# A change to a kernel

A Trainium2 kernel in Tile. Each change is traced through the code before it is run; then its result is given, and at the end why.

## The inputs

From the reference program:

~~~python
D_MODEL = 1024
BATCH = 1
SEQ = 1024
DEPTH = 2
GRID_W = 64
NA_HEAD_DIM = 64
NA_WIDTH = D_MODEL // 2
NA_HEADS = NA_WIDTH // NA_HEAD_DIM
NA_WIN_R = 8
NA_WIN_C = 16
HY_WIDTH = D_MODEL // 2
HY_SHORT = 3
HY_EMB = 33
HY_FFN = 64
HY_TARGET = 1e-2
HY_FAST_PCT = 0.3
HY_SLOW_PCT = 1.5
SG_WIDTH = D_MODEL // 2
SG_GROUPS = 8
SG_CHUNK = 128
CV_WIDTH = D_MODEL // 2
CV_KERNEL = 31
MLP_HIDDEN = 4 * D_MODEL
N_EVEN = (DEPTH + 1) // 2
N_ODD = DEPTH // 2
EPS = 1e-6
kernel_name = 'hybrid_natten_hyena_gmlp_conformer_encoder'
_first_inputs = setup_inputs
_narrow_inputs = setup_inputs
~~~

The reference program's inputs, by name, type and shape:

~~~text
x: float32 [1, 1024, 1024]
norm_g: float32 [2, 2, 1024]
ev_w_in: float32 [1, 1024, 3072]
ev_rpb: float32 [1, 8, 15, 31]
hy_conv_w: float32 [1, 3, 1536]
hy_conv_b: float32 [1, 1536]
hy_w1: float32 [1, 33, 64]
hy_b1: float32 [1, 64]
hy_w2: float32 [1, 64, 64]
hy_b2: float32 [1, 64]
hy_w3: float32 [1, 64, 64]
hy_b3: float32 [1, 64]
hy_freq: float32 [1, 64]
hy_w_out: float32 [1, 64, 1024]
hy_skip: float32 [1, 512]
ev_w_out: float32 [1, 1024, 1024]
od_w_in: float32 [1, 1024, 2048]
sg_ln_g: float32 [1, 512]
sg_ln_b: float32 [1, 512]
sg_w: float32 [1, 8, 128, 128]
sg_b: float32 [1, 8, 128]
cv_dw_w: float32 [1, 31, 512]
cv_dw_b: float32 [1, 512]
cv_ln_g: float32 [1, 512]
cv_ln_b: float32 [1, 512]
od_w_out: float32 [1, 1024, 1024]
mlp_w1: float32 [2, 1024, 4096]
mlp_w2: float32 [2, 4096, 1024]
final_g: float32 [1024]
~~~

## The kernel

This version passes the check below. Parts that the changes do not touch are left out, as marked.

~~~python
import math
from itertools import chain
from contextlib import ExitStack
import numpy as np
import concourse.bass as bass
import concourse.tile as tile
from concourse import mybir
F32 = mybir.dt.float32
F32R = mybir.dt.float32r
AF = mybir.ActivationFunctionType
ALU = mybir.AluOpType
AX = mybir.AxisListType
PSUM = bass.MemoryType.PSUM
P = 128
D = 1024
T = 1024
HB = 512
EPS = 1e-6
# ... lines 19 to 22 left out
FWD_SPAN, FWD_LEAD = 50, 0
HEADS_SPAN, SPEC_LEAD = 50, 4
REST_SPAN = 36
CONV_SPAN, LEAD = 175, 11
TAP_SPAN = (34.0, 38.0, 38.0, 38.0)
# ... lines 28 to 33 stand in the diff
SPEC_POOL = (1, 0)
SGU_SIDE = (1, 4)
V_NG = 0
V_FG = 32
V_CW = 40
# ... lines 39 to 47 left out
class Builder:
    def __init__(self, ctx, tc, A, out):
        self.tc, self.nc, self.A, self.out = tc, tc.nc, A, out
# ... lines 51 to 53 left out
        self.sm = pool("sm", 4)
        self.wr = pool("wr", 2)
        self.wp = pool("wp", 2)
# ... lines 57 to 59 left out
        self.dr = pool("dr", 1, space=bass.MemoryType.DRAM)
# ... lines 61 to 68 left out
        self.panels = []
        self.pending = None
        self.tails, self.early = [], []
        self.wp2 = None
        self.limit, self.split_eng = 1 << 30, nc.gpsimd
        self.x0d = [self.dr.tile([P, 1024], F32, name=f"x0d{c}") for c in range(4)]
        self.w2d = [self.dr.tile([P, 1024], F32, name=f"w2d{c}") for c in range(4)]
        self.attd = [self.dr.tile([P, 1024], F32, name=f"attd{c}") for c in range(3)]
        self.ud = self.dr.tile([4, P, 2, HB], F32, name="ud")
# ... lines 78 to 90 stand in the diff
        return self.ps.tile([P, HB], F32, name="bank", tag="bank")
    def v(self, col, p=slice(0, P)):
        return self.vec[p, col:col + 1]
    def hi_lo(self, src, hi, lo, eng=None):
        self.nc.scalar.copy(out=hi, in_=src)
        (eng or self.nc.vector).tensor_tensor(out=lo, in0=src, in1=hi.bitcast(F32), op=ALU.subtract)
    def split4(self, src, tile=None):
        tile = tile or (lambda: self.t4(F32R))
        hi, lo = tile(), tile()
        self.hi_lo(src, hi, lo)
        return hi, lo
    def load_parts(self, src, raw, tile):
        t = raw()
        self.nc.sync.dma_start(out=t, in_=src)
        return self.split4(t, tile)
    def _load(self, i):
        if i < min(len(self.panels), self.limit) and i not in self.raw:
            r = self.wr.tile([P, 1024], F32, name="wraw", tag="wraw")
            self.nc.sync.dma_start(out=r, in_=self.panels[i])
            self.raw[i] = r
# ... lines 111 to 122 stand in the diff
    def panel(self, ahead=1):
        i = self.used
        self.used += 1
        for k in range(i, i + 1 + ahead):
# ... lines 127 to 138 stand in the diff
        r = self.sm.tile([P, 8], F32, name="is_r", tag="is_r")
        t = self.sm.tile([P, 8], F32, name="is_t", tag="is_t")
        nc.scalar.activation(out=s[:, :n], in_=var, func=AF.Sqrt)
        nc.vector.reciprocal(out=r[:, :n], in_=s[:, :n])
        nc.vector.tensor_tensor(out=t[:, :n], in0=r[:, :n], in1=r[:, :n], op=ALU.mult)
        nc.vector.tensor_tensor(out=t[:, :n], in0=t[:, :n], in1=var, op=ALU.mult)
        nc.vector.tensor_scalar(out=t[:, :n], in0=t[:, :n], scalar1=-0.5, scalar2=1.5,
                                op0=ALU.mult, op1=ALU.add)
        o = self.sm.tile([P, 8], F32, name="is_o", tag="is_o")
        nc.vector.tensor_tensor(out=o[:, :n], in0=r[:, :n], in1=t[:, :n], op=ALU.mult)
        return o
    def token_sums(self, acc, b=None, start=True, stop=True, n=8):
        b = self.bank() if b is None else b
        for j in range(n):
            self.nc.tensor.matmul(out=b[:, j:j + 1], lhsT=acc[:, j * P:(j + 1) * P], rhs=self.ones[:, 0:1],
                                  start=start and j == 0, stop=stop and j == n - 1)
        return b
    def spread_half(self, c):
        b = self.bank()
        for j in range(c.shape[1]):
            self.nc.tensor.matmul(out=b[:, j * P:(j + 1) * P], lhsT=c[:, j:j + 1].broadcast_to([P, P]),
                                  rhs=self.ident, start=True, stop=True)
        return b
# ... lines 162 to 166 left out
    def rstd(self, acc, n, got, o=None):
        b = self.token_sums(acc)
        var = self.sm.tile([P, 8], F32, name="var", tag="var")
        self.nc.vector.tensor_scalar(out=var, in0=b[:, 0:8], scalar1=1.0 / n, scalar2=EPS,
                                     op0=ALU.mult, op1=ALU.add)
        got.append(self.inv_sqrt(var, 8))
        yield
        got.append(self.spread(got[0], o))
        yield
# ... lines 176 to 188 stand in the diff
        if first:
            nc.scalar.activation(out=acc, in_=x, func=AF.Square)
        else:
            s = self.t4()
            nc.scalar.activation(out=s, in_=x, func=AF.Square)
            nc.vector.tensor_tensor(out=acc, in0=acc, in1=s, op=ALU.add)
    def scaled_parts(self, x, gcol):
        hi, lo = self.tp(), self.tp()
        self.nc.scalar.activation(out=hi, in_=x, func=AF.Identity, scale=self.v(gcol))
        self.nc.vector.scalar_tensor_tensor(out=lo, in0=x, scalar=self.v(gcol), in1=hi.bitcast(F32),
                                            op0=ALU.mult, op1=ALU.subtract)
        return hi, lo
    def scaled_input(self):
        nc = self.nc
        xg = []
        self.acc = acc = self.t4()
# ... lines 205 to 250 left out
    def filter_phase(self, st, fo, q):
# ... lines 252 to 254 left out
        res = []
# ... lines 256 to 272 left out
        for pan, cs, x in terms:
# ... lines 274 to 280 left out
    def filters(self, st):
# ... lines 282 to 296 left out
        for q in (0, 2, 1, 3):
# ... lines 298 to 301 left out
            pan = self.load_parts(self.A["dftf"][q], self.tx, lambda: self.tx(F32R))
# ... lines 303 to 308 left out
            for kc in range(2):
# ... lines 310 to 321 left out
                else:
                    def onto(x, op, flip=False):
# ... lines 324 to 335 left out
        var = self.sm.tile([P, 8], F32, name="var", tag="var")
# ... lines 337 to 368 left out
    def project(self, pan, act, evac, chunks=range(8)):
        for _ in self.project_steps(pan, act, evac, chunks):
            pass
    def project_steps(self, pan, act, evac, chunks=range(8)):
        chunks = list(chunks)
        bs = [self.bank(), self.bank()]
# ... lines 375 to 386 left out
    def two_panels(self, xg_steps, each=None):
        pans = [self.panel(1), self.panel(0)]
        banks = [[self.bank(), self.bank()] for _ in pans]
        c = 0
        for n, xg in enumerate(xg_steps):
            while c < len(xg):
                for pan, bs in zip(pans, banks):
                    s = slice(c * P, (c + 1) * P)
                    for h in range(2):
                        hs = slice(h * HB, (h + 1) * HB)
                        self.mm3(bs[h], (pan[0][:, s], pan[1][:, s]), (xg[c][0][:, hs], xg[c][1][:, hs]), c == 0, c == 7)
                c += 1
            if each is not None:
                each(n)
        self.early = banks
    def first_products(self):
        hid, got = self.filter_hidden(), {}
# ... lines 404 to 411 left out
        self.rb = self.rbp.tile([P, 1024], F32, name="rb")
        scales = self.rstd(self.acc, D, [], self.rb)
        banks = []
        for n, _ in enumerate(self.project_steps(self.panel(), got["xg"], lambda b, hs: banks.append(b))):
# ... lines 416 to 421 left out
    def panel_product(self, xg, evac):
        if self.early:
            for h, b in enumerate(self.early.pop(0)):
                evac(b, slice(h * HB, (h + 1) * HB))
        else:
            yield from self.project_steps(self.panel(), xg, evac)
    def hyena_in(self, c, xg):
        nc, rb = self.nc, self.rb
# ... lines 430 to 432 left out
            def evac(b, hs):
                nc.vector.tensor_tensor(out=p[:, hs], in0=b, in1=rb[:, hs], op=ALU.mult)
# ... lines 435 to 450 left out
        def tail():
            uv = u.rearrange("p (r q) -> p q r", q=4)
            for rc in range(2):
                b = self.bank()
                for q in range(4):
                    nc.tensor.transpose(out=b[:, q * P:(q + 1) * P],
                                        in_=uv[:, q, rc * P:(rc + 1) * P], identity=self.ident)
                t = self.t2()
                nc.scalar.copy(out=t, in_=b)
                nc.sync.dma_start(
                    out=self.ud[:, :, rc, c * P:(c + 1) * P].rearrange("q r c -> r q c"),
                    in_=t.rearrange("r (q c) -> r q c", q=4))
            nc.sync.dma_start(out=self.x0d[c], in_=ys[0])
            w2 = self.t4()
            nc.vector.scalar_tensor_tensor(out=w2, in0=u, scalar=self.v(V_SKIP + c), in1=ys[0],
                                           op0=ALU.mult, op1=ALU.mult)
            nc.sync.dma_start(out=self.w2d[c], in_=w2)
        self.tails.append(tail)
    def qkv(self, i, xg, res):
        nc, rb = self.nc, self.rb
# ... lines 471 to 480 left out
        res[i] = [(qk[hb], vs[hb]) for hb in range(2)]
# ... lines 482 to 485 left out
        sq, kh, kl = self.t4(F32R), self.t4(F32R), self.t4(F32R)
        nc.scalar.copy(out=sq[a], in_=q[a])
        nc.vector.tensor_tensor(out=sq[z], in0=q[a], in1=sq.bitcast(F32)[a], op=ALU.subtract)
        nc.scalar.copy(out=kh[a], in_=k[a])
# ... lines 490 to 509 left out
    def softmax(self, R, qk, edge, inner):
        nc = self.nc
        sq, kh, kl = qk
# ... lines 513 to 519 left out
        for lo, hi in pieces:
# ... lines 521 to 525 left out
            nc.vector.tensor_tensor_reduce(
                out=e[:, lo:hi], in0=b[:, :hi - lo], in1=tab[:, off + lo:off + hi],
                scale=-1.0, scalar=(3e38 if m is None else m), op0=ALU.add, op1=ALU.min, accum_out=m2)
            m = m2
        sm = self.sm.tile([P, 1], F32, name="sum", tag="sum")
# ... lines 531 to 538 left out
    def heads(self, i, forms, last):
        nc = self.nc
        o = self.t4()
        for hb in range(2):
            hd = 2 * i + hb
# ... lines 544 to 559 left out
    def values_product(self, i, hb, u, probs, vs, o):
# ... lines 561 to 566 left out
        first, last = min(j0 for _, j0, _ in probs), max(j0 + n for _, j0, n in probs)
        pts = []
        for jp in range(first, last, 2):
            b = self.bank()
            pt = self.t2(F32R), self.t2(F32R)
            lo, hi = 0, HB
            for jj in range(2):
                for r, (e, j0, n) in enumerate(probs):
# ... lines 575 to 581 left out
                    lo, hi = (lo + P, hi) if s.start == 0 else (lo, hi - P)
# ... lines 583 to 602 left out
    def conv_forward(self, us, res, kc):
        nc = self.nc
        re, im = slice(0, HB), slice(HB, 1024)
        load = lambda q: self.load_parts(self.ud[q].rearrange("r k c -> r (k c)"), lambda: self.tp(F32), self.tp)
        if not us:
            us += [load(0), load(1)]
        for q in range(4):
            if q % 2 == 0:
                pan = self.panel()
# ... lines 612 to 632 left out
    def conv_spectrum(self, res, z, other):
        nc = self.nc
        re, im = slice(0, HB), slice(HB, 1024)
        for kc in range(2):
# ... lines 637 to 656 left out
            parts = {k: self.split4(zz[k], self.tp) for k in (0, 3, 1, 2)}
            z.append([parts[k] for k in range(4)])
            yield 4.0
    def conv_inverse(self, z):
        nc = self.nc
        ve, po = nc.vector, nc.gpsimd
        hy = [self.t4() for _ in range(4)]
        x0, w2 = [], []
# ... lines 665 to 670 left out
        for q in range(4):
            pan = self.panel()
            for c in range(4):
                ob = self.bank()[:, :256]
                n = 0
                for kc in range(2):
                    for cs in range(2):
                        l = slice(cs * HB + c * P, cs * HB + (c + 1) * P)
                        r = slice(cs * HB + kc * 256, cs * HB + (kc + 1) * 256)
                        zt = z[kc][q]
                        self.mm3(ob, (zt[0][:, l], zt[1][:, l]), (pan[0][:, r], pan[1][:, r]), n == 0, n == 3)
                        n += 1
                t = self.t2()
                ve.scalar_tensor_tensor(out=t[:, :256], in0=ob, scalar=self.fscale[:, c:c + 1],
                                        in1=x0[c][:, q, :], op0=ALU.mult, op1=ALU.mult)
# ... lines 686 to 698 stand in the diff
        first = 0
        if last is not None:
            pans = [self.panel(), self.panel(0)]
            banks = [[self.bank(), self.bank()] for _ in range(4)]
            for c in range(4):
                for f in range(4):
                    s = slice(f % 2 * HB + c * P, f % 2 * HB + (c + 1) * P)
                    for h in range(2):
                        hs = slice(h * HB, (h + 1) * HB)
# ... lines 708 to 714 left out
        for pq in range(first, 4):
            pan = self.panel()
            for ff in range(2):
# ... lines 718 to 722 left out
                yield from self.project_steps((pan[0][:, ff * HB:], pan[1][:, ff * HB:]), act,
                                              lambda b, hs: add(f, b, hs), range(4))
                if last is not None:
                    last(f, xs[f])
    def attended(self):
        res = []
        for t in self.attd:
            x = self.t4()
            self.nc.sync.dma_start(out=x, in_=t)
# ... lines 732 to 780 stand in the diff
        def products():
            self.split_eng = self.nc.vector
            for c in range(4):
                yield from self.gate(c, xg, rb, gated)
            u = [None] * 4
            vp = [(self.tx(F32R), self.tx(F32R)) for _ in range(4)]
            ln = self.tx()
            self.nc.sync.dma_start(out=ln.rearrange("p (k c) -> p k c", k=2), in_=self.A["lnrow"])
            yield from self.units(xg, rc, u, vp, ln)
            yield from self.sgu(u, vp, res)
        def convolution():
            nc = self.nc
            ring = [self.t4() for _ in range(RING)]
            for c in range(4):
                yield from self.depthwise(gated, c, conv, ring)
                if c == 1:
                    total = self.t4()
                    nc.gpsimd.tensor_tensor(out=total, in0=conv[0], in1=conv[1], op=ALU.add)
                elif c == 2:
                    nc.gpsimd.tensor_tensor(out=total, in0=total, in1=conv[c], op=ALU.add)
# ... lines 801 to 809 stand in the diff
        def sig(b, hs):
            t = w[hs.start // HB]
            nc.vector.tensor_tensor(out=t, in0=b, in1=rb[:, hs], op=ALU.mult)
            nc.scalar.activation(out=t, in_=t, func=AF.Sigmoid)
            nc.vector.tensor_tensor(out=t, in0=t, in1=rb[:, hs], op=ALU.mult)
        yield from self.panel_product(xg, sig)
        a = self.t4()
        yield from self.panel_product(xg, lambda b, hs: nc.vector.tensor_tensor(
            out=a[:, hs], in0=b, in1=w[hs.start // HB], op=ALU.mult))
        gated.append(a)
    def units(self, xg, rc, u, vp, ln):
# ... lines 821 to 823 left out
        for which in (1, 0):
            bs = [self.bank() for _ in range(8)]
            for pc in range(4):
                pan = self.panel()
# ... lines 828 to 851 left out
    def depthwise(self, gated, c, conv, ring):
# ... lines 853 to 860 left out
        order = [15] + [j for j in range(31) if j != 15]
        side = order[1:1 + 2 * SIDE_TAPS[c]:2]
        main = [j for j in order if j not in side]
        done = 0
# ... lines 865 to 888 left out
    def sgu_norm(self, v, mv, ln, vp):
        nc = self.nc
        mean, var = (mv.rearrange("p (t k) -> p k t", k=2)[:, k, :] for k in range(2))
        ve = self.sm.tile([P, 8], F32, name="var", tag="var")
# ... lines 893 to 895 left out
        for t in range(8):
# ... lines 897 to 901 left out
            for gp in range(4):
                src = g.rearrange("p (g c) -> p g c", g=8)[:, 2 * gp:2 * gp + 2, :]
# ... lines 904 to 907 left out
    def sgu(self, u, vp, out):
        nc = self.nc
        pan = self.panel()
# ... lines 911 to 929 left out
        res = []
# ... lines 931 to 944 left out
    def conv_norm(self, conv, total, out):
# ... lines 946 to 951 left out
        for c in range(4):
# ... lines 953 to 956 left out
            if c == 0:
                acc = self.t4()
# ... lines 959 to 962 left out
        var = self.sm.tile([P, 8], F32, name="var", tag="var")
        nc.vector.tensor_scalar(out=var, in0=b[:, 0:8], scalar1=1.0 / 512, scalar2=EPS, op0=ALU.mult, op1=ALU.add)
        r = self.inv_sqrt(var, 8)
        yield 3.0
        rb = self.spread(r)
        yield 1.0
        res = []
        for c in range(4):
            nc.vector.tensor_tensor(out=conv[c], in0=conv[c], in1=rb, op=ALU.mult)
            nc.scalar.activation(out=conv[c], in_=conv[c], func=AF.Silu, scale=self.v(V_CG + c),
                                 bias=self.v(V_CLB + c))
# ... lines 974 to 1028 stand in the diff
        hyena = lambda c: [A["w_in0"][12 + 4 * part + c] for part in (1, 2, 0)]
        heads = lambda i: [A["w_in0"][4 * part + i] for part in range(3)]
        pn += hyena(0) + hyena(1) + heads(0) + hyena(2) + heads(1) + heads(2) + hyena(3) + heads(3)
        for q in range(4):
            pn.append(A["dftc"][q])
        for pq in range(4):
            pn.append(A["w_out0"][0, pq])
        for q in range(4):
# ... lines 1037 to 1043 stand in the diff
        for which in (1, 0):
            for pc in range(4):
                pn.append(A["w_in1t"][which, pc])
        pn.append(A["sgw"])
# ... lines 1048 to 1054 stand in the diff
                xg, st = self.first_products()
                weave(chain(self.hyena_in(0, xg), self.hyena_in(1, xg), self.qkv(0, xg, forms)), 64,
                      chain(self.filters(st), self.filter_spectrum()), FILT_SPAN, FILT_LEAD)
            with tc.tile_pool(name="ep", bufs=4) as self.epool, tc.tile_pool(name="bp", bufs=2) as self.bpool:
                weave(self.heads(0, forms, False), 24, chain(self.hyena_in(2, xg), self.qkv(1, xg, forms)), H0_SPAN, H0_LEAD)
                weave(self.heads(1, forms, False), 24, chain(self.qkv(2, xg, forms), self.hyena_in(3, xg)), H1_SPAN, H1_LEAD)
                res, z = [([None, None], [None, None]) for _ in range(2)], []
                us = []
                weave(self.heads(2, forms, False), 24, chain(self.qkv(3, xg, forms), self.conv_forward(us, res, 0)), FWD_SPAN, FWD_LEAD)
# ... lines 1064 to 1087 stand in the diff
def weave(a, na, b, nb, lead=0.0, whole=True):
    done, left = [-lead, 0.0], [a, b]
    while left[0] is not None or (whole and left[1] is not None):
        k = 0 if left[1] is None or (left[0] is not None and done[0] / na <= done[1] / nb) else 1
        try:
# ... lines 1093 to 1105 stand in the diff
def cols(v):
    v = np.asarray(v)
    return v.reshape(-1, P).T
def layouts(i):
    A = {}
    g = {k: np.asarray(v) for k, v in i.items()}
    f32 = np.float32
    A["xT"] = np.ascontiguousarray(g["x"][0].T.reshape(8, P, T).transpose(1, 0, 2))
# ... lines 1114 to 1124 left out
    for k, n in enumerate(("hy_b1", "hy_b2", "hy_b3", "hy_freq")):
# ... lines 1126 to 1128 left out
    A["ident"] = np.eye(P, dtype=f32)
    A["w_in0"] = panels_fm(g["ev_w_in"][0])
    A["w_in1"] = panels_fm(g["od_w_in"][0])
    w = g["od_w_in"][0][:, :1024].reshape(4, 2, P, 2, HB)
    A["w_in1t"] = np.ascontiguousarray(w.transpose(3, 0, 2, 1, 4)).reshape(2, 4, P, 1024)
# ... lines 1134 to 1142 stand in the diff
    A["fo"] = np.ascontiguousarray(np.concatenate([g["hy_w_out"][0]] * 2, 0))
    wf = np.zeros((P, 3, P), f32)
    for k, n in enumerate(("hy_w1", "hy_w2", "hy_w3")):
        m = g[n][0]
        r = m.shape[0]
        wf[:r, k, :64] = m
        wf[r:2 * r, k, 64:] = m
    A["wf"] = wf.reshape(P, 384)
    order = np.arange(T).reshape(256, 4).T.reshape(-1)
# ... lines 1152 to 1191 left out
def kernel(**inputs):
# ... lines 1193 to 1196 left out
    arrays, A = {}, {}
    for name, a in layouts(inputs).items():
        arrays[f"in_{name}_dram"] = a
        A[name] = nc.dram_tensor(f"in_{name}_dram", a.shape, mybir.dt.from_np(a.dtype), kind="ExternalInput").ap()
# ... lines 1201 to 1205 left out
    got = r.results[0]["out_0_dram"]
    return np.ascontiguousarray(got.transpose(2, 1, 0).reshape(1, T, D))
~~~

## The check

Each version is built for the chip and then run in the instruction-level simulator with its race detector on. The run must end, and the outputs must be finite and agree with the reference within bounds. A version can fail by a data race, a semaphore race, a deadlock, NaN or inf, wrong values, a read of memory that it has not written, or a refusal by the build. The simulator fills memory that was never written with NaN and refuses most reads of bytes that still belong to an earlier tile. Tile gives a tile its slot at its first write; tiles of one tag take their slots in the order in which the code first writes them, while other ready work may be reordered; a deadlock over slots is found when the kernel is built. The race detector takes semaphore waits and drains, with what follows from them, as order. Queue order serves between TensorE's matmuls and transposes, except in the row-tile case below; on another engine it does not order a compute instruction's write after an earlier compute instruction's read, whatever the distance. It also counts as data races, when nothing orders them, two engines on one PSUM bank and 32-partition quadrant, reads included; two matmuls from different row tiles of one tiling mode into one bank and quadrant; and two Pool instructions in which different Q7 cores both read or both write the same 16 partitions, the cores being counted from each operand's start partition. A wait on an engine's compute instruction covers its earlier compute instructions. Most reads of SBUF or PSUM bytes last written under another tensor's name are refused, padding included.

## Change 1, to the kernel above

~~~diff
--- before.py
+++ after.py
@@ -28,6 +28,8 @@
 NORM_LEAD = 2
 HY0 = 2.0
 FIRST_SCALES, FIRST_HID = (1, 5), 3
+FIRST_NORM = ((1, 4), (1, 7))
+W_AHEAD, STEP_AHEAD = 7, 1
 SPEC_STEP = 2
 SIDE_TAPS = (12, 12, 12, 15)
 RING = 2
@@ -78,13 +80,14 @@
         self.bd = [[self.dr.tile([P, 1024], F32, name=f"bd{k}{q}") for q in range(4)] for k in range(2)]
         self.hspec = [[self.dr.tile([P, 1024], F32, name=f"hs{k}{q}") for q in range(4)] for k in range(2)]
         self.raw, self.split, self.used = {}, {}, 0
-        self.extra = -1
     def tx(self, dt=F32):
         return self.xp.tile([P, 1024], dt, name="tx", tag="tx")
     def tp(self, dt=F32R):
         return self.pp.tile([P, 1024], dt, name="tp", tag="tp")
     def t4(self, dt=F32):
         return self.ar.tile([P, 1024], dt, name="t4", tag="t4")
+    def wx(self, dt=F32):
+        return self.wp2.tile([P, 1024], dt, name="wx", tag="wx")
     def t2(self, dt=F32):
         return self.k2.tile([P, HB], dt, name="t2", tag="t2")
     def bank(self):
@@ -111,12 +114,11 @@
     def _split(self, i):
         if i < min(len(self.panels), self.limit) and i not in self.split:
             self._load(i)
-            if i == self.extra:
-                hi, lo = self.tp(), self.tp()
+            if self.wp2 is not None and i % 3 == 2:
+                hi, lo = self.wx(F32R), self.wx(F32R)
             else:
-                pool = self.wp2 if self.wp2 is not None and i % 3 == 2 else self.wp
-                hi = pool.tile([P, 1024], F32R, name="whi", tag="whi")
-                lo = pool.tile([P, 1024], F32R, name="wlo", tag="wlo")
+                hi = self.wp.tile([P, 1024], F32R, name="whi", tag="whi")
+                lo = self.wp.tile([P, 1024], F32R, name="wlo", tag="wlo")
             self.hi_lo(self.raw.pop(i), hi, lo, self.split_eng)
             self.raw[i] = None
             self.split[i] = (hi, lo)
@@ -127,12 +129,12 @@
             self._split(k)
         self._load(i + 1 + ahead)
         return self.split.pop(i) if i in self.split else None
-    def mm3(self, out, lhs, rhs, start, stop):
+    def mm3(self, out, lhs, rhs, start, stop, onto=False):
         (lh, ll), (rh, rl) = lhs, rhs
         mm = self.nc.tensor.matmul
-        mm(out=out, lhsT=lh, rhs=rh, start=start, stop=False)
-        mm(out=out, lhsT=lh, rhs=rl, start=False, stop=False)
-        mm(out=out, lhsT=ll, rhs=rh, start=False, stop=stop)
+        mm(out=out, lhsT=lh, rhs=rh, start=start, stop=False, skip_group_check=onto)
+        mm(out=out, lhsT=lh, rhs=rl, start=False, stop=False, skip_group_check=onto)
+        mm(out=out, lhsT=ll, rhs=rh, start=False, stop=stop, skip_group_check=onto)
     def inv_sqrt(self, var, n):
         nc = self.nc
         s = self.sm.tile([P, 8], F32, name="is_s", tag="is_s")
@@ -176,13 +178,17 @@
     def first_panels(self, xg, acc):
         got = []
         steps = self.rstd(acc, D, got)
-        def parts():
-            yield xg[:2]
-            next(steps)
-            yield xg[:5]
-            next(steps)
-            yield xg
-        self.two_panels(parts())
+        pans = [self.panel(1), self.panel(0)]
+        banks = [[self.bank(), self.bank()] for _ in pans]
+        for h in range(2):
+            hs = slice(h * HB, (h + 1) * HB)
+            for c in range(8):
+                s = slice(c * P, (c + 1) * P)
+                for pan, bs in zip(pans, banks):
+                    self.mm3(bs[h], (pan[0][:, s], pan[1][:, s]), (xg[c][0][:, hs], xg[c][1][:, hs]), c == 0, c == 7)
+                if (h, c) in FIRST_NORM:
+                    next(steps)
+        self.early = banks
         return got
     def add_square(self, acc, x, first):
         nc = self.nc
@@ -686,13 +692,6 @@
                 (ve if q == 3 else po).tensor_tensor(out=hy[c].rearrange("p (r q) -> p q r", q=4)[:, q, :],
                                                      in0=t[:, :256], in1=w2[c][:, q, :], op=ALU.add)
         return hy
-    def take_residual(self, f, x, xs, acc, gcol, parts, store=None):
-        xs.append(x)
-        if store is not None:
-            self.nc.sync.dma_start(out=store[f], in_=x)
-        self.add_square(acc, x, f == 0)
-        if gcol is not None:
-            parts.append(self.scaled_parts(x, gcol + f))
     def out_half(self, act, xs, source, last=None):
         def add(f, b, hs):
             self.nc.vector.tensor_tensor(out=xs[f][:, hs], in0=b, in1=xs[f][:, hs], op=ALU.add)
@@ -732,49 +731,352 @@
             res.append(self.split4(x))
         res.append(self.split4(self.last_heads))
         return res
-    def mlp(self, xs, xg, acc, gcol, keep):
-        nc = self.nc
-        _, rb = self.first_panels(xg, acc)
-        h = {}
-        def s1(c):
-            t = self.t4(F32R), self.t4(F32R)
-            h[c] = t
-            def evac(b, hs):
-                r = self.t2()
-                nc.vector.scalar_tensor_tensor(out=r, in0=b, scalar=0.0, in1=rb[:, hs], op0=ALU.max, op1=ALU.mult)
-                nc.scalar.activation(out=r, in_=r, func=AF.Square)
-                self.hi_lo(r, t[0][:, hs], t[1][:, hs])
-            run(self.panel_product(xg, evac))
-        nb = 8
-        acc2 = self.t4()
-        parts, done = [], []
-        store = None
-        if keep is not None:
-            store = [self.dr.tile([P, 1024], F32, name=f"xd{keep}{f}") for f in range(8)]
-        def s2(b):
-            for dq in range(4):
-                pan = self.panel()
-                for dd in range(2):
-                    f = 2 * dq + dd
-                    bs = [self.bank(), self.bank()]
-                    for n in range(4):
-                        for hh in range(2):
-                            hs = slice(hh * HB, (hh + 1) * HB)
-                            s = slice(n * 256 + dd * P, n * 256 + (dd + 1) * P)
-                            self.mm3(bs[hh], (pan[0][:, s], pan[1][:, s]),
-                                     (h[4 * b + n][0][:, hs], h[4 * b + n][1][:, hs]), n == 0, n == 3)
-                    for hh in range(2):
-                        hs = slice(hh * HB, (hh + 1) * HB)
-                        nc.vector.tensor_tensor(out=xs[f][:, hs], in0=bs[hh], in1=xs[f][:, hs], op=ALU.add)
-                    if b == nb - 1:
-                        self.take_residual(f, xs[f], done, acc2, gcol, parts, store)
-            for n in range(4):
-                del h[4 * b + n]
-        for kind, i in mlp_order():
-            if kind == 2 and i == nb - 1 and gcol is None:
-                return self.finish(xs, h)
-            (s1 if kind == 1 else s2)(i)
-        return done, parts, acc2, store
+    def split2(self, src, tile):
+        self.hi_lo(src, tile[:, :HB], tile[:, HB:])
+        return tile[:, :HB], tile[:, HB:]
+    def mlp_input(self, l, gcol):
+        nc = self.nc
+        store = [self.dr.tile([P, 1024], F32, name=f"xm{l}{f}") for f in range(8)]
+        acc = self.t4()
+        ops, even = {}, []
+        tiles = [self.tp] * 7 + [self.t4r] * 7 + [self.tp] * 9 + [self.t4r] * 5
+        lo, hi = slice(0, HB), slice(HB, 1024)
+        self.mlp_state = store, acc, ops
+        self.w1q = self.w1_operands(l)
+        self.w1_ready = []
+        def take(f, x):
+            nc.sync.dma_start(out=store[f], in_=x)
+            self.add_square(acc, x, f == 0)
+            xg = self.t4()
+            nc.scalar.activation(out=xg, in_=x, func=AF.Identity, scale=self.v(gcol + f))
+            if f % 2 == 0:
+                even.append(xg)
+                return
+            xe, j = even.pop(), f // 2
+            tile = lambda: tiles.pop(0)()
+            ops[1, j] = self.split2(xe[:, lo], tile())
+            a, b = self.t4(), self.t4()
+            nc.vector.tensor_tensor(out=a[:, hi], in0=xg[:, hi], in1=xe[:, hi], op=ALU.subtract)
+            nc.vector.tensor_tensor(out=b[:, lo], in0=a[:, hi], in1=xe[:, lo], op=ALU.add)
+            nc.vector.tensor_tensor(out=b[:, hi], in0=b[:, lo], in1=xg[:, lo], op=ALU.subtract)
+            nc.vector.tensor_tensor(out=a[:, lo], in0=xe[:, lo], in1=xe[:, hi], op=ALU.subtract)
+            for (p, q), src in (((6, 4), b), ((5, 7), a), ((2, 3), xg)):
+                h, l_ = self.split4(src, tile)
+                ops[p, j] = h[:, lo], l_[:, lo]
+                ops[q, j] = h[:, hi], l_[:, hi]
+            while f > 2 and len(self.w1_ready) < (2, 4, W_AHEAD)[j - 1]:
+                self.w1_ready.append(next(self.w1q))
+        return take
+    def t4r(self):
+        return self.t4(F32R)
+    def w1_operands(self, l):
+        nc = self.nc
+        raws = []
+        def load(p):
+            if p < 16:
+                r = (self.wr.tile([P, 1024], F32, name="wraw", tag="wraw"),
+                     self.wp.tile([P, 1024], F32, name="whi", tag="whi"))
+                for t, i in zip(r, (2 * p, 2 * p + 1)):
+                    nc.sync.dma_start(out=t, in_=self.A["w1"][l, i])
+                raws.append(r)
+        add = lambda o, a, b: nc.vector.tensor_tensor(out=o, in0=a, in1=b, op=ALU.add)
+        lo, hi = slice(0, HB), slice(HB, 1024)
+        load(0)
+        for p in range(16):
+            if p > 0:
+                load(p + 1)
+            r1, r2 = raws.pop(0)
+            split = lambda src: self.split2(src, self.tx(F32R))
+            yield split(r1[:, lo])
+            s, t = self.t4(), self.t4()
+            add(s[:, lo], r2[:, lo], r2[:, hi])
+            add(s[:, hi], s[:, lo], r1[:, lo])
+            yield split(s[:, hi])
+            add(t[:, lo], r1[:, lo], r2[:, lo])
+            yield split(t[:, lo])
+            yield split(s[:, lo])
+            yield split(r1[:, hi])
+            yield split(r2[:, hi])
+            if p == 0:
+                load(1)
+            add(t[:, hi], s[:, hi], r1[:, hi])
+            yield split(t[:, hi])
+    def w1_operand(self):
+        while len(self.w1_ready) < W_AHEAD:
+            w = next(self.w1q, None)
+            if w is None:
+                break
+            self.w1_ready.append(w)
+        return self.w1_ready.pop(0)
+    def mlp(self, l, gcol):
+        self.mlp_first()
+        return self.mlp_second(l, gcol)
+    def mlp_first(self):
+        nc = self.nc
+        store, acc, ops = self.mlp_state
+        got = []
+        self.rbm = rbm = self.t4()
+        steps = self.rstd(acc, D, got, rbm)
+        self.hd = {(i, s): self.dr.tile([P, 1024], F32, name=f"hd{i}{s}") for i in range(1, 8) for s in range(8)} \
+            if not hasattr(self, "hd") else self.hd
+        tt = lambda o, a, b, op: nc.vector.tensor_tensor(out=o, in0=a, in1=b, op=op)
+        ho, h1 = slice(0, HB), slice(HB, 1024)
+        ORDER = (1, 6, 7, 5, 2, 4, 3)
+        def product(i, bank, w, j, onto=False):
+            self.mm3(bank, (w[0][:, j * P:(j + 1) * P], w[1][:, j * P:(j + 1) * P]), ops[i, j],
+                     not onto and j == 0, j == 3, onto)
+        def hidden(z, o, hs, sign):
+            nc.vector.scalar_tensor_tensor(out=o, in0=z, scalar=0.0, in1=rbm[:, hs],
+                                           op0=ALU.max if sign > 0 else ALU.min, op1=ALU.mult)
+            nc.scalar.activation(out=o, in_=o, func=AF.Square)
+        for p in range(16):
+            z1, z2 = self.wp.tile([P, 1024], F32, name="wlo", tag="wlo"), self.wx()
+            u, u3, h11, z21 = z1[:, ho], z1[:, h1], z2[:, ho], z2[:, h1]
+            step, cols = p // 2, slice(p % 2 * HB, (p % 2 + 1) * HB)
+            def put(i, t):
+                nc.sync.dma_start(out=self.hd[i, step][:, cols], in_=t)
+            if p == 0:
+                bank = {i: self.bank() for i in ORDER}
+                ws = {i: self.w1_ready.pop(0) for i in ORDER}
+                for j in range(4):
+                    for i in ORDER:
+                        product(i, bank[i], ws[i], j)
+                next(steps)
+                nc.scalar.copy(out=u, in_=bank[1])
+                tt(h11, bank[2], u, ALU.add)
+                tt(u, u, bank[6], ALU.subtract)
+                tt(u3, bank[7], u, ALU.add)
+                tt(z21, bank[4], u3, ALU.add)
+                tt(u3, bank[5], u3, ALU.add)
+                tt(u, bank[5], u, ALU.add)
+                tt(u, bank[3], u, ALU.add)
+                next(steps)
+                hidden(u3, u3, h1, -1)
+                hidden(h11, h11, ho, 1)
+                hidden(z21, z21, ho, -1)
+                hidden(u, u, h1, 1)
+            else:
+                b1, b6, b7, b5 = [self.bank() for _ in range(4)]
+                for i, b in zip(ORDER, (b1, b6, b7, b5, b1, b7, b5)):
+                    w = self.w1_operand()
+                    for j in range(4):
+                        product(i, b, w, j, i in (2, 4, 3))
+                    if i == 1:
+                        nc.scalar.copy(out=u, in_=b1)
+                    elif i == 6:
+                        tt(u, u, b6, ALU.subtract)
+                    elif i == 7:
+                        tt(u3, b7, u, ALU.add)
+                    elif i == 5:
+                        tt(u3, b5, u3, ALU.add)
+                        hidden(u3, u3, h1, -1)
+                    elif i == 2:
+                        hidden(b1, h11, ho, 1)
+                    elif i == 4:
+                        tt(z21, b7, u, ALU.add)
+                        hidden(z21, z21, ho, -1)
+                    else:
+                        tt(u, b5, u, ALU.add)
+                        hidden(u, u, h1, 1)
+            h12, h22, h21 = u, u3, z21
+            g = lambda o, a, b, op: nc.gpsimd.tensor_tensor(out=o, in0=a, in1=b, op=op)
+            put(1, h11)
+            put(2, h21)
+            put(3, h22)
+            t1, t3, v, t4 = [self.t2() for _ in range(4)]
+            g(t1, h11, h12, ALU.subtract)
+            put(5, t1)
+            g(t3, h22, h12, ALU.subtract)
+            put(7, t3)
+            g(v, t3, h11, ALU.add)
+            put(6, v)
+            g(t4, v, h21, ALU.subtract)
+            put(4, t4)
+    def w2_steps(self, l):
+        nc = self.nc
+        A11, A12, A21, A22 = [self.A["w2"][l, i // 2, i % 2] for i in range(4)]
+        s2d = [self.dr.tile([P, 1024], F32, name=f"sd{l}{s}") for s in range(8)]
+        groups = (((1, A11), (6, (A21, A22, A11))), ((2, A12), (7, (A11, A21))),
+                  ((4, A22), (5, (A21, A22))), ((3, (s2d, A12)),))
+        add = lambda o, a, b: nc.vector.tensor_tensor(out=o, in0=a, in1=b, op=ALU.add)
+        order = [(g, s) for g in range(4) for s in range(8)]
+        raw = {}
+        def wtile():
+            self.wturn = (getattr(self, "wturn", 0) + 1) % 3
+            if self.wturn == 0:
+                return self.wr.tile([P, 1024], F32, name="wraw", tag="wraw")
+            return self.wp.tile([P, 1024], F32, name="whi", tag="whi") if self.wturn == 1 else \
+                self.wp.tile([P, 1024], F32, name="wlo", tag="wlo")
+        def load(n):
+            if n >= len(order):
+                return
+            g, s = order[n]
+            w = []
+            for src in {0: (A11, A21, A22), 1: (A12, A11, A21), 2: (A22, A21), 3: (s2d, A12)}[g]:
+                t = wtile()
+                nc.sync.dma_start(out=t, in_=src[s])
+                w.append(t)
+            h = []
+            for i, _ in groups[g]:
+                t = self.tp(F32) if g < 3 else self.t4()
+                nc.sync.dma_start(out=t, in_=self.hd[i, s])
+                h.append(t)
+            raw[n] = w, h
+        load(0)
+        for n, (g, s) in enumerate(order):
+            load(n + 1)
+            w, h = raw.pop(n)
+            tile = lambda: self.tx(F32R)
+            if g == 0:
+                t = self.wx()
+                add(t, w[1], w[2])
+                add(t, t, w[0])
+                nc.sync.dma_start(out=s2d[s], in_=t)
+                ws = [w[0], t]
+            elif g == 1:
+                t = self.wx()
+                add(t, w[1], w[2])
+                ws = [w[0], t]
+            elif g == 2:
+                t = self.wx()
+                add(t, w[0], w[1])
+                ws = [w[0], t]
+            else:
+                t = self.wx()
+                add(t, w[0], w[1])
+                ws = [t]
+            act = self.tp if g < 3 else self.t4r
+            yield [(self.split4(a, tile), self.split4(b, act)) for a, b in zip(ws, h)]
+    def mlp_second(self, l, gcol):
+        nc = self.nc
+        store = self.mlp_state[0]
+        tt = lambda o, a, b, op: nc.vector.tensor_tensor(out=o, in0=a, in1=b, op=op)
+        ho, h1 = slice(0, HB), slice(HB, 1024)
+        acc = self.t4()
+        keep = [self.dr.tile([P, 1024], F32, name=f"xd{f}") for f in range(8)] if gcol is not None else None
+        parts, sq = {}, {}
+        steps = self.w2_steps(l)
+        ready = [next(steps)]
+        def group(banks, fresh, tail=None):
+            for s in range(8):
+                work = ready.pop(0)
+                if tail is not None:
+                    tail(s)
+                nxt = next(steps, None)
+                if nxt is not None:
+                    ready.append(nxt)
+                for (w, h), bs, new in zip(work, banks, fresh):
+                    for dp in range(4):
+                        for g in range(2):
+                            c = slice(g * HB + dp * P, g * HB + (dp + 1) * P)
+                            r = slice(g * HB, (g + 1) * HB)
+                            self.mm3(bs[dp], (w[0][:, c], w[1][:, c]), (h[0][:, r], h[1][:, r]),
+                                     new and s == 0 and g == 0, s == 7 and g == 1, not new)
+        def squared(f, hs, last=False):
+            x = xs[f][:, hs]
+            if f == 1 and hs == ho or f == 1 and hs == h1:
+                nc.scalar.activation(out=acc[:, hs], in_=x, func=AF.Square)
+                return
+            q = self.t2()
+            nc.scalar.activation(out=q, in_=x, func=AF.Square)
+            tt(acc[:, hs], acc[:, hs], q, ALU.add)
+        def done(f, hs):
+            if gcol is None:
+                return
+            nc.sync.dma_start(out=keep[f][:, hs], in_=xs[f][:, hs])
+            if f not in parts:
+                parts[f] = self.tp(), self.tp()
+            x, (hi, lo) = xs[f][:, hs], parts[f]
+            nc.scalar.activation(out=hi[:, hs], in_=x, func=AF.Identity, scale=self.v(gcol + f))
+            nc.vector.scalar_tensor_tensor(out=lo[:, hs], in0=x, scalar=self.v(gcol + f), in1=hi.bitcast(F32)[:, hs],
+                                           op0=ALU.mult, op1=ALU.subtract)
+        b1, b6 = [[self.bank() for _ in range(4)] for _ in range(2)]
+        group((b1, b6), (True, True))
+        xs = []
+        for f in range(8):
+            x = self.t4()
+            nc.sync.dma_start(out=x, in_=store[f])
+            xs.append(x)
+        us = [self.t4() for _ in range(2)]
+        u = [us[dp // 2][:, dp % 2 * HB:(dp % 2 + 1) * HB] for dp in range(4)]
+        for dp in range(4):
+            nc.scalar.copy(out=u[dp], in_=b1[dp])
+            tt(u[dp], u[dp], b6[dp], ALU.subtract)
+        b7 = [self.bank() for _ in range(4)]
+        def residuals(s):
+            if s in (1, 2, 3, 4):
+                dp = s - 1
+                tt(xs[2 * dp][:, h1], xs[2 * dp][:, h1], u[dp], ALU.add)
+                tt(xs[2 * dp + 1][:, ho], xs[2 * dp + 1][:, ho], u[dp], ALU.subtract)
+                tt(xs[2 * dp + 1][:, h1], xs[2 * dp + 1][:, h1], u[dp], ALU.subtract)
+        group((b1, b7), (False, True), residuals)
+        for dp in range(4):
+            x = xs[2 * dp][:, ho]
+            tt(x, b1[dp], x, ALU.add)
+            x = xs[2 * dp + 1][:, h1]
+            tt(x, x, b7[dp], ALU.subtract)
+        b5 = [self.bank() for _ in range(4)]
+        group((b7, b5), (False, True))
+        for dp in range(4):
+            for b, hs in ((b7, ho), (b5, h1)):
+                x = xs[2 * dp + 1][:, hs]
+                tt(x, x, b[dp], ALU.subtract)
+        scale = iter(()) if gcol is not None else self.final_scale(xs, ho, acc, [])
+        def early(s):
+            if s < 4:
+                squared(2 * s + 1, ho)
+                squared(2 * s + 1, h1)
+                squared(2 * s, ho)
+                done(2 * s + 1, ho)
+                done(2 * s, ho)
+                done(2 * s + 1, h1)
+            else:
+                for _ in range((1, 1, 4, 4)[s - 4]):
+                    next(scale, None)
+        if gcol is not None:
+            self.limit = 1 << 30
+        group((b5,), (False,), early)
+        last = []
+        for dp in range(4):
+            f = 2 * dp
+            x = xs[f][:, h1]
+            tt(x, b5[dp], x, ALU.add)
+            if gcol is not None:
+                squared(f, h1)
+                done(f, h1)
+            else:
+                q = self.t2()
+                nc.scalar.activation(out=q, in_=x, func=AF.Square)
+                last.append(q)
+        if gcol is None:
+            run(self.final_scale(xs, h1, acc, last))
+            return
+        return [parts[f] for f in range(8)], acc, keep
+    def final_scale(self, xs, hs, acc, last):
+        nc = self.nc
+        a = acc[:, hs]
+        b = self.token_sums(a, stop=not last, n=4)
+        for k, q in enumerate(last):
+            self.token_sums(q, b, start=False, stop=k == len(last) - 1, n=4)
+        var = self.sm.tile([P, 8], F32, name="var", tag="var")
+        nc.vector.tensor_scalar(out=var[:, :4], in0=b[:, :4], scalar1=1.0 / D, scalar2=EPS,
+                                op0=ALU.mult, op1=ALU.add)
+        r = self.inv_sqrt(var[:, :4], 4)
+        yield
+        rb = self.spread_half(r[:, :4])
+        rs = self.t2()
+        nc.scalar.copy(out=rs, in_=rb)
+        yield
+        for f in range(8):
+            x = xs[f][:, hs]
+            if f % 4 == 3:
+                nc.scalar.activation(out=x, in_=x, func=AF.Copy, scale=self.v(V_FG + f))
+                nc.gpsimd.tensor_tensor(out=x, in0=x, in1=rs, op=ALU.mult)
+            else:
+                nc.vector.scalar_tensor_tensor(out=x, in0=x, scalar=self.v(V_FG + f), in1=rs,
+                                               op0=ALU.mult, op1=ALU.mult)
+            nc.sync.dma_start(out=self.out[:, f, hs], in_=x)
+            yield
     def odd_mixer(self, xg, acc, store):
         rc, rb = self.first_panels(xg, acc)
         gated, conv, sums, xs, res = [], [], [], [], {}
@@ -801,9 +1103,8 @@
             sums.append(total)
         weave(products(), 133, convolution(), CONV_SPAN, lead=LEAD)
         weave(self.out_half(res["c"], xs, lambda f: store[f]), 1, self.conv_norm(conv, sums[0], res), 1, NORM_LEAD)
-        parts, done, acc2 = [], [], self.t4()
-        run(self.out_half(res["a"], xs, None, lambda f, x: self.take_residual(f, x, done, acc2, V_NG + 24, parts)))
-        return done, parts, acc2
+        take = self.mlp_input(1, V_NG + 24)
+        run(self.out_half(res["a"], xs, None, take))
     def gate(self, c, xg, rb, gated):
         nc = self.nc
         w = [self.t2(), self.t2()]
@@ -974,55 +1275,6 @@
             res.append(self.split4(conv[c], self.tp))
             yield 2.0
         out["a"] = res
-    def finish(self, xs, h):
-        nc = self.nc
-        pans = [self.panel() for _ in range(4)]
-        def scale(hs, w, acc, last):
-            n = w // P
-            b = self.token_sums(acc, stop=False, n=n)
-            for k, q in enumerate(last):
-                self.token_sums(q, b, start=False, stop=k == len(last) - 1, n=n)
-            var = self.sm.tile([P, 8], F32, name="var", tag="var")
-            nc.vector.tensor_scalar(out=var[:, :n], in0=b[:, :n], scalar1=1.0 / D, scalar2=EPS,
-                                    op0=ALU.mult, op1=ALU.add)
-            r = self.inv_sqrt(var[:, :n], n)
-            yield
-            rb = self.spread_half(r[:, :n])
-            rs = self.t4()
-            nc.scalar.copy(out=rs[:, :w], in_=rb[:, :w])
-            yield
-            for f in range(8):
-                x = xs[f][:, hs]
-                if f % 4 == 3:
-                    nc.scalar.activation(out=x, in_=x, func=AF.Copy, scale=self.v(V_FG + f))
-                    nc.gpsimd.tensor_tensor(out=x, in0=x, in1=rs[:, :w], op=ALU.mult)
-                else:
-                    nc.vector.scalar_tensor_tensor(out=x, in0=x, scalar=self.v(V_FG + f), in1=rs[:, :w],
-                                                   op0=ALU.mult, op1=ALU.mult)
-                nc.sync.dma_start(out=self.out[:, f, hs], in_=x)
-                yield
-        steps = iter(())
-        for lo, w in ((0, 512), (512, 512)):
-            hs = slice(lo, lo + w)
-            acc, last = self.t4(), []
-            for f in range(8):
-                pan, dd = pans[f // 2], f % 2
-                b = self.bank()
-                for n in range(4):
-                    s = slice(n * 256 + dd * P, n * 256 + (dd + 1) * P)
-                    self.mm3(b[:, :w], (pan[0][:, s], pan[1][:, s]), (h[28 + n][0][:, hs], h[28 + n][1][:, hs]), n == 0, n == 3)
-                x = xs[f][:, hs]
-                nc.vector.tensor_tensor(out=x, in0=b[:, :w], in1=x, op=ALU.add)
-                q = acc if f == 0 else self.t4()
-                nc.scalar.activation(out=q[:, :w], in_=x, func=AF.Square)
-                if f > 5:
-                    last.append(q)
-                elif f:
-                    nc.vector.tensor_tensor(out=acc[:, :w], in0=acc[:, :w], in1=q[:, :w], op=ALU.add)
-                for _ in range((0, 1, 0, 0, 1, 2, 3, 3)[f]):
-                    next(steps, None)
-            steps = scale(hs, w, acc, last)
-        run(steps)
     def build(self):
         A, nc = self.A, self.nc
         pn = self.panels
@@ -1037,7 +1289,7 @@
             pn.append(A["dfti"][q])
         for pq in range(4):
             pn.append(A["w_out0"][1, pq])
-        self.mlp_panels(0)
+        before_mlp = len(pn)
         for c in range(4):
             pn.append(A["w_in1"][12 + c])
             pn.append(A["w_in1"][8 + c])
@@ -1048,7 +1300,6 @@
         for half in range(2):
             for pq in range(4):
                 pn.append(A["w_out1"][half, pq])
-        self.mlp_panels(1)
         forms, tc = {}, self.tc
         with tc.tile_pool(name="rbp", bufs=1) as self.rbp, tc.tile_pool(name="k2", bufs=13) as self.k2:
             with tc.tile_pool(name="xa", bufs=5) as self.xp:
@@ -1064,24 +1315,17 @@
                 spectrum = self.conv_spectrum(res, z, self.conv_forward(us, res, 1))
                 weave(self.heads(3, forms, True), HEADS_SPAN, spectrum, 60, SPEC_LEAD, whole=False)
         with tc.tile_pool(name="k2", bufs=4) as self.k2, tc.tile_pool(name="xb", bufs=9) as self.xp, \
-                tc.tile_pool(name="wp2", bufs=1) as self.wp2:
+                tc.tile_pool(name="wp2", bufs=2) as self.wp2:
             xs = []
             self.split_eng = nc.vector
             weave(spectrum, REST_SPAN, self.out_half(self.attended(), xs, lambda f: A["xT"][:, f, :]), 41)
             hy = [self.split4(t, self.tp) for t in self.conv_inverse(z)]
-            parts, done, acc = [], [], self.t4()
-            run(self.out_half(hy, xs, None, lambda f, x: self.take_residual(f, x, done, acc, V_NG + 8, parts)))
-            xs, parts, acc, store = self.mlp(xs, parts, acc, V_NG + 16, 0)
-            xs, parts, acc = self.odd_mixer(parts, acc, store)
-            self.extra = len(pn) - 1
-            self.mlp(xs, parts, acc, None, None)
-    def mlp_panels(self, l):
-        for kind, i in mlp_order():
-            if kind == 1:
-                self.panels.append(self.A["w1"][l, i])
-            else:
-                for dq in range(4):
-                    self.panels.append(self.A["w2"][l, i, dq])
+            self.limit = before_mlp
+            take = self.mlp_input(0, V_NG + 8)
+            run(self.out_half(hy, xs, None, take))
+            parts, acc, store = self.mlp(0, V_NG + 16)
+            self.odd_mixer(parts, acc, store)
+            self.mlp(1, None)
 def run(steps):
     for _ in steps:
         pass
@@ -1093,13 +1337,6 @@
             done[k] += next(left[k])
         except StopIteration:
             left[k] = None
-def mlp_order():
-    o = [(1, c) for c in range(6)]
-    for b in range(8):
-        o.append((2, b))
-        if b < 7:
-            o += [(1, 4 * b + c) for c in (6, 7, 8, 9) if 4 * b + c < 32]
-    return o
 def panels_fm(w):
     k, n = w.shape
     return np.ascontiguousarray(w.reshape(k // P, P, n // P, P).transpose(2, 1, 0, 3)).reshape(n // P, P, k)
@@ -1134,9 +1371,10 @@
     for k, n in enumerate(("ev_w_out", "od_w_out")):
         w = g[n][0].reshape(2, 4, P, 4, 2, P)
         A[f"w_out{k}"] = np.ascontiguousarray(w.transpose(0, 3, 2, 4, 1, 5)).reshape(2, 4, P, 1024)
-    A["w1"] = np.stack([panels_fm(g["mlp_w1"][l]) for l in range(2)])
-    w = g["mlp_w2"].reshape(2, 8, 4, P, 4, 256)
-    A["w2"] = np.ascontiguousarray(w.transpose(0, 1, 4, 3, 2, 5)).reshape(2, 8, 4, P, 1024)
+    w = g["mlp_w1"].reshape(2, 4, 2, P, 32, P)
+    A["w1"] = np.ascontiguousarray(w.transpose(0, 4, 3, 2, 1, 5)).reshape(2, 32, P, 1024)
+    w = g["mlp_w2"].reshape(2, 8, 2, 2, P, 4, 2, P)
+    A["w2"] = np.ascontiguousarray(w.transpose(0, 6, 3, 1, 4, 2, 5, 7)).reshape(2, 2, 2, 8, P, 1024)
     A["sgw"] = np.ascontiguousarray(g["sg_w"][0].transpose(2, 0, 1)).reshape(P, 1024)
     A["lnrow"] = np.ascontiguousarray(np.stack([np.broadcast_to(g[n][0][None], (P, HB))
                                                 for n in ("sg_ln_g", "sg_ln_b")], 1))
~~~

### Trace

1. Inventory, in diff order.
- Constants: `FIRST_NORM`, `W_AHEAD=7`, `STEP_AHEAD`.
- `extra` goes. `wx` arrives, one tag in `wp2`.
- `_split` sends `i % 3 == 2` to `wx`. `mm3` gains `onto`.
- `first_panels` loops halves outermost over four banks. `take_residual` goes.
- The old `mlp` becomes `split2`, `mlp_input`, `w1_operands`, `mlp_first`, `w2_steps`, `mlp_second` and `final_scale`, with DRAM tiles `xm`, `hd`, `sd`, `xd`.
- `odd_mixer` ends with `mlp_input`. `finish`, `mlp_panels` and `mlp_order` go.
- `wp2` gets bufs=2 and `limit = before_mlp`. The `w1`/`w2` layouts change.

2. Is W1 laid out for the new reads? `reshape(2, 4, 2, P, 32, P)` splits k into j, e, p; the transpose gives panel n as [p, e, j, q]. With r1 = panel 2p and r2 = panel 2p+1, r1 lo/hi are A11/A12 and r2 lo/hi are A21/A22. The yields are A11, A21+A22+A11, A11+A21, A21+A22, A12, A22, A11+A12+A21+A22. That is the sequence of `ORDER = (1, 6, 7, 5, 2, 4, 3)`.

3. Do the activation operands pair with them? Let xe be the even chunk (B11, B12) and xg the odd one (B21, B22). `a` hi = B22-B12, `b` lo = B22-B12+B11, `b` hi = `b` lo-B21, `a` lo = B11-B12. The keys (6,4), (5,7), (2,3) match Winograd's form with A21 and A22 negated, so the lower outputs come out negative.

4. Recombination at p=0: u=P1; h11=P2+u=C11; u=P1-P6; u3=P7+u; z21=P4+u3=-C21; u3=P5+u3=-C22; u=u+P5+P3=C12. The calls `hidden(u3, u3, h1, -1)` and `hidden(z21, z21, ho, -1)` use min, and the square removes the sign. Correct.

5. Trips p=1, 8, 15: banks are (b1,b6,b7,b5,b1,b7,b5). P2 lands on b1 after `nc.scalar.copy(out=u, in_=b1)`; P4 lands on b7 after `tt(u3, b7, u, ALU.add)`; P3 lands on b5 after u3 took P5. Are the bits set for the adds? The Trainium skill's PSUM page says a matmul without `first_mm` adds where the bit is set. Each bank holds one chain whose first product wrote all 512 columns, and no other start hits that bank between. The final sums equal p=0's. Each DVE instruction has one PSUM input.

6. Banks at p=0: seven products plus `token_sums` make eight, a count `units` also takes. `spread` comes after every product bank except none: all seven are read before the second `next(steps)`. No bank waits on a later instruction.

7. Operand supply: 16 trips times 7 is 112 yields; 7 are popped at p=0 and 105 later. `w1_operand` breaks on exhaustion with a nonempty list. `tx` has nine slots; tiles are consumed in production order, so waiting tiles need only earlier instructions. `raws`: load(0), load(1) at the end of p=0, load(p+1) before popping p; at most two pairs live, matching `wr` and `wp` at 2.

8. Could `whi` deadlock against panels? Layer 0: 24+4+4+4+4 gives `before_mlp` = 40. Panels 36 and 37 serve f=0..3; `load(0)` takes a `whi` after them, 38 goes to `wx`, and 39 takes the other `whi`. Layer 1 is tighter: 40+8+8+1+8=65, so 63 and 64 both need `whi` while r2 of p=0 holds one. Order is r2(0), 63, 64, r2(1). Panel 64 waits for 63's matmuls of f=4,5, which do not need 64; r2(1) waits for a tile whose readers are already written. No cycle.

9. `tp` during the last half: `tiles` has 28 entries for four j of 7. At f=5 seven more `tp` may have to wait for the activations, which f=6,7 matmuls release. Those need banks, panels and `xs` already allocated, and evacuation adds in place. The `pp` and `ar` sizes are left out; the old code held 16 `tp` parts and at least twelve h tiles in `t4`. The new peak in `mlp_second` is about 15 `t4`; whether it fits cannot be checked with these sizes left out. The new `wp2` is 2 x 4 KiB, as two tags of one were.

10. Hidden store: `put` writes 1:h11, 2:h21, 3:h22, 5:h11-h12, 7:h22-h12, 6:7+h11, 4:6-h21. Step p//2, half p%2; all eight steps are fully written. The Pool operands are SBUF only. Four `t2` match bufs=4. Layer 1 rewrites `hd` after layer 0's reads, on tracked DRAM tiles.

11. W2: transpose (0,6,3,1,4,2,5,7) gives [l, d, e, s, p, g, dp, q], hidden chunk 4s+2g+e, output 2dp+d. `c = g*HB+dp*P` and `r` on half g agree with `hd`. Group sums are 6: A21+A22+A11 (kept in `s2d`), 7: A11+A21, 5: A21+A22, 3: s2d+A12. `s2d[s]` is written in group 0, before group 3 reads it. Raw weights: three per step over `wraw`, `whi`, `wlo`; two steps make six, two of each tag.

12. Residual signs: u=P1-P6 is taken before group 1. Even lo gets b1=P1+P2. Odd hi loses u, then P7, then P5. Odd lo loses u, then P7+P4. Even hi gains u, then P5+P3. All four quarters are right. Bank demand is 8 in groups 0 to 2 and 4 in group 3, leaving room for `final_scale`.

13. Are the squares complete? At s=0, f=1 initialises both halves of `acc` before f=0 adds. Odd hi enter in `early`, and even hi either by `squared` or through `last`. `final_scale` has 1+1+8 yields, matched by (1,1,4,4). The four `last` tiles in `t2` are read before the second `rs`; the first `rs` is freed by instructions already written. `parts` gets all four half writes per pair, and `hi.bitcast(F32)[:, hs]` reads only the written half.

14. `first_panels`: four banks, both halves complete 8 chunks, two `next(steps)` fill `got`, and `early` is popped as before. `limit` is lifted before this. The last readers of the removed names are gone in the printed lines. `skip_group_check` cannot be confirmed from the page; the Trainium skill does not say.

15. Weighing: algebra, layouts and slot orders all close. The riskiest new access is the accumulation onto b7 and b5 after a DVE read, closed by the fresh flag `not onto and j == 0` with one chain per bank and tracked dependences. Residual risk is in unseen `ar`/`pp` sizes and numerical tolerance. The forecast is a pass.

Verdict before the run: it passes the check (chance of passing: 80 in 100).

### Result

The version passed the check. It also gave the right result on a Trainium2 chip.

## Why change 1 passed

A near version deadlocked:

~~~text
DeadlockException: Deadlock detected!
Tile tp_10421 (needed by I-10423, InstTensorScalarPtr from kernel.py::987) is waiting for a slot of tag 'tp' (without tag= or offset=, a tile's tag is its name) of pool 'parts' (bufs=16); all of that tag's slots are held by tp_10229, tp_10230, tp_10234, tp_10235, tp_10291, tp_10292, tp_10296, tp_10297, tp_10353, tp_10354, tp_10358, tp_10359, tp_10369, tp_10415, tp_10416, tp_10420.
Tile whi_10800 (needed by I-10802, InstTensorCopy from kernel.py::98) is waiting for a slot of tag 'whi' (without tag= or offset=, a tile's tag is its name) of pool 'wp' (bufs=2); all of that tag's slots are held by whi_10635, whi_10794.
[cut]
~~~

From that version to this one (the hunks that bear on the fault; 7 others are left out):

~~~diff
--- before.py
+++ after.py
@@ -916,5 +919,5 @@
             h = []
             for i, _ in groups[g]:
-                t = self.tp(F32)
+                t = self.tp(F32) if g < 3 else self.t4()
                 nc.sync.dma_start(out=t, in_=self.hd[i, s])
                 h.append(t)
@@ -943,5 +946,6 @@
                 add(t, w[0], w[1])
                 ws = [t]
-            yield [(self.split4(a, tile), self.split4(b, self.tp)) for a, b in zip(ws, h)]
+            act = self.tp if g < 3 else self.t4r
+            yield [(self.split4(a, tile), self.split4(b, act)) for a, b in zip(ws, h)]
     def mlp_second(self, l, gcol):
         nc = self.nc
~~~

The tightest place is `group((b5,), (False,), early)` in layer 0. There `done` takes `parts[f] = self.tp(), self.tp()` for eight chunks. That makes 16 tiles, all kept for the next stage, and the message gives `bufs=16`. The kernel fits because the last group takes nothing from that tag: `t = self.tp(F32) if g < 3 else self.t4()` and `act = self.tp if g < 3 else self.t4r`.

The near version used `tp` for both. Its holders are four each from s=0, 1 and 2 (12), then tp_10415, tp_10416 and tp_10420 of s=3, which makes 15 parts. The sixteenth, tp_10369, is likely the raw activation for step 4. tp_10421, the `lo` written by `scalar_tensor_tensor`, is the last part. The raw tile is freed only once `split4` has read it, and that split needs two `tp` tiles of its own, which are first written after tp_10421. So nothing can free a slot. The `whi` wait is likely downstream: panels of `odd_mixer` behind the same block.

The deciding rule, tiles of one tag being first written in code order, is the stated Tile rule. The slot count comes from the message. The seven hunks left out are not tested separately.

The trace in hindsight. The forecast was right, but no step counted the 16 kept parts against `tp` in the last group. Step 9 came nearest and counted only `t4` for `mlp_second`, with the pool sizes left out.

Step 8 holds. In `pans = [self.panel(), self.panel(0)]` the first call splits 62 and only loads 63, and `panel(0)` splits nothing more. Panel 63 is split by the next `panel()`, after f=3 has started `w1_operands`, so the order r2(0), 63, 64, r2(1) is right.

The pass settles the doubts about `ar` and `pp` sizes, about `skip_group_check` and about tolerance. The chip run also gave right results. Steps 5 and 12 recount correctly. Step 11 does too, except that "three per step" holds only for groups 0 and 1: groups 2 and 3 load two raw weights per step, which asks for fewer slots.

To carry over. When a prefetching generator and a routine that keeps its outputs draw on one Tile tag, add the kept tiles to the prefetched raw and split tiles at the last trips and compare with `bufs`.
